# A change to a kernel

A Trainium2 kernel in Tile for eight cores. Each change is traced through the code before it is run; then its result is given, and at the end why.

## The inputs

From the reference program:

~~~python
D_MODEL = 1024
BATCH = 1
SEQ = 256
DEPTH = 1
DEC_BATCH = 1
DEC_SEQ = 1024
PAST_LEN = 512
GRID_W = 64
D_CONV = 512
CONV_WIDTH = 31
N_HEADS_NA = 8
HEAD_DIM = 64
D_ATTN = N_HEADS_NA * HEAD_DIM
NA_ROWS_MAX = 8
NA_COLS = 16
N_EXPERTS = 16
D_EXPERT = 2048
EC_CAPACITY = 2
N_MOD = 6
EPS = 1e-6
D_IN = 2 * D_CONV + 3 * D_ATTN + 2 * D_MODEL
kernel_name = "hybrid_conformer_natten_ec_diffusion_step"
_drawn_inputs = setup_float32
def setup_float32(seed: int = 0) -> dict:
    key = jax.random.key(0)
    ks = jax.random.split(key, 24)
    def nrm(k, shape, scale):
        return jax.random.normal(k, shape, jnp.float32) * scale
    L = DEPTH
    return {
        'x_prompt': nrm(ks[0], (BATCH, SEQ, D_MODEL), 1.0),
        'x_sample': nrm(ks[1], (DEC_BATCH, DEC_SEQ, D_MODEL), 1.0),
        'cache_ctx_k': nrm(ks[2], (DEC_BATCH, L, PAST_LEN, N_HEADS_NA, HEAD_DIM), 1.0),
        'cache_ctx_v': nrm(ks[3], (DEC_BATCH, L, PAST_LEN, N_HEADS_NA, HEAD_DIM), 1.0),
        'c': nrm(ks[4], (DEC_BATCH, D_MODEL), 1.0),
        'c_ctx': nrm(ks[5], (D_MODEL,), 1.0),
        'w_ada': nrm(ks[6], (L, D_MODEL, N_MOD * D_MODEL), 0.5 * D_MODEL ** -0.5),
        'b_ada': nrm(ks[7], (L, N_MOD * D_MODEL), 0.02),
        'norm1_g': 1.0 + nrm(ks[8], (L, D_MODEL), 0.02),
        'w_in': nrm(ks[9], (L, D_MODEL, D_IN), D_MODEL ** -0.5),
        'conv_dw_w': nrm(ks[10], (L, CONV_WIDTH, D_CONV), CONV_WIDTH ** -0.5),
        'conv_dw_b': nrm(ks[11], (L, D_CONV), 0.02),
        'conv_ln_g': 1.0 + nrm(ks[12], (L, D_CONV), 0.02),
        'conv_ln_b': nrm(ks[13], (L, D_CONV), 0.02),
        'w_conv_pw': nrm(ks[14], (L, D_CONV, D_MODEL), D_CONV ** -0.5),
        'na_rpb': nrm(ks[15], (L, N_HEADS_NA, 2 * NA_ROWS_MAX - 1, 2 * NA_COLS - 1), 0.1),
        'w_attn_o': nrm(ks[16], (L, D_ATTN, D_MODEL), D_ATTN ** -0.5),
        'w_out': nrm(ks[17], (L, D_MODEL, D_MODEL), D_MODEL ** -0.5),
        'norm2_g': 1.0 + nrm(ks[18], (L, D_MODEL), 0.02),
        'w_router': nrm(ks[19], (L, D_MODEL, N_EXPERTS), D_MODEL ** -0.5),
        'w_gate_e': nrm(ks[20], (L, N_EXPERTS, D_MODEL, D_EXPERT), D_MODEL ** -0.5),
        'w_up_e': nrm(ks[21], (L, N_EXPERTS, D_MODEL, D_EXPERT), D_MODEL ** -0.5),
        'w_down_e': nrm(ks[22], (L, N_EXPERTS, D_EXPERT, D_MODEL), D_EXPERT ** -0.5),
        'final_g': 1.0 + nrm(ks[23], (D_MODEL,), 0.02),
    }
def setup_float32(seed=0):
    import zlib
    import numpy as np
    out = dict(_drawn_inputs(seed))
    spreads = {}
    factors = {'cache_ctx_k': 6.553,
     'cache_ctx_v': 5.582,
     'norm1_g': 3.104,
     'conv_dw_b': 8.0,
     'conv_ln_g': 8.0,
     'conv_ln_b': 8.0,
     'na_rpb': 174.183,
     'norm2_g': 7.209,
     'final_g': 23.729}
    for name, (base, spread) in spreads.items():
        noise = np.random.default_rng([zlib.crc32(name.encode()), seed]).standard_normal(out[name].shape)
        drawn = base * np.exp(spread * noise) if base else spread * noise
        out[name] = __import__('jax').numpy.asarray(drawn.astype(out[name].dtype))
    for name, factor in factors.items():
        out[name] = (out[name] * factor).astype(out[name].dtype)
    return out
def setup_inputs():
    return {k: jnp.asarray(v).astype(jnp.bfloat16) for k, v in setup_float32(0).items()}
~~~

## The kernel

This version passes the check below. Parts that the changes do not touch are left out, as marked.

~~~python
import contextlib
import numpy as np
import concourse.bass as bass
import concourse.tile as tile
from concourse import mybir
from concourse.kernels.custom_comms.mesh import tile_mesh_allgather_device, tile_mesh_alltoall_device
F32 = mybir.dt.float32
BF = mybir.dt.bfloat16
HF = mybir.dt.float16
AF = mybir.ActivationFunctionType
ALU = mybir.AluOpType
AX = mybir.AxisListType
ALL = ("core_a", "core_b", "hbm")
GROUPS = [list(range(8))]
NEG = -1e30
EPS = 1e-6
def input_shard_spec():
    return {
        "cache_ctx_k": (None, None, None, ALL, None),
        "cache_ctx_v": (None, None, None, ALL, None),
        "w_ada": (None, None, ALL),
        "b_ada": (None, ALL),
        "conv_dw_w": (None, None, ALL),
        "conv_dw_b": (None, ALL),
        "na_rpb": (None, ALL, None, None),
        "w_gate_e": (None, ALL, None, None),
        "w_up_e": (None, ALL, None, None),
        "w_down_e": (None, ALL, None, None),
    }
def _constants():
    c = np.zeros((128, 736), np.float32)
    p = np.arange(128)
    c[:, 0:128] = np.eye(128)
    c[:, 128:256] = (p[:, None] < p[None, :])
    qc = p % 64
    cs = np.clip(qc - 8, 0, 48)
    kc = np.arange(64)
    ok = (kc[None, :] >= cs[:, None]) & (kc[None, :] < cs[:, None] + 16)
    c[:, 256:320] = np.where(ok, 0.0, NEG)
    for d in range(31):
        c[d, 320 + 78 - d] = 1.0
        c[d, 320 + 142 - d] = 1.0
    c[:, 520] = p
    c[:, 521] = p % 32
    c[:, 592:600] = 0.0
    c[:, 524:588] = np.concatenate([np.eye(64), np.eye(64)], 0)
    c[:, 600:728] = (p[:, None] % 32) == (p[None, :] % 32)
    return c
def kernel(tc: tile.TileContext, ins: dict, outs: list) -> None:
    nc = tc.nc
    V, S, G, T, Y = nc.vector, nc.scalar, nc.gpsimd, nc.tensor, nc.sync
    y_prompt, y_sample, state_k, state_v = outs
    top = contextlib.ExitStack()
    with top:
        wring = top.enter_context(tc.sbuf_pool(name="wring", bufs=3))
        keep = top.enter_context(tc.sbuf_pool(name="keep", bufs=1))
        pid_y = Y.partition_id()
        ctab = nc.inline_tensor(_constants())
        c32 = keep.tile([128, 736], F32, name="c32")
        Y.dma_start(c32[:, 0:128], ctab[:, 0:128])
        ident32 = c32[:, 0:128]
        iota = c32[:, 520:521]
        iota32 = c32[:, 521:522]
        identb = keep.tile([128, 128], BF, name="identb")
        V.tensor_copy(identb[:], ident32)
        identh = keep.tile([128, 128], HF, name="identh")
        V.tensor_copy(identh[:], ident32)
        trib = keep.tile([128, 128], BF, name="trib")
        onesb = keep.tile([128, 128], BF, name="onesb")
        V.memset(onesb[:], 1.0)
        onesh = keep.tile([128, 128], HF, name="onesh")
        V.memset(onesh[:], 1.0)
        iorow = keep.tile([128, 128], BF, name="iorow")
        G.iota(iorow[:], pattern=[[1, 128]], base=0, channel_multiplier=0, allow_small_or_imprecise_dtypes=True)
        epsc = keep.tile([128, 1], F32, name="epsc")
        V.memset(epsc[:], EPS)
        warm = keep.tile([128, 1], F32, name="warm")
        S.activation(warm[:], epsc[:], AF.Sqrt)
        def rsqrt(out, in_):
            n = out.shape[0]
            S.activation(out, in_, AF.Sqrt, bias=epsc[0:n])
            V.reciprocal(out, out)
        pb = contextlib.ExitStack()
        sB = pb.enter_context(tc.sbuf_pool(name="sB", bufs=1))
        sX = pb.enter_context(tc.sbuf_pool(name="sX", bufs=1, reuse_waits="tile"))
        pa = contextlib.ExitStack()
        sA = pa.enter_context(tc.sbuf_pool(name="sA", bufs=1))
        wada = sA.tile([128, 8, 768], BF, name="wada")
        Y.dma_start(wada[:, 0:2, :], ins["w_ada"][0, 0:256, :].rearrange("(k p) f -> p k f", p=128))
        VV = sB.tile([128, 1344], HF, name="VV")
        V.memset(VV[:], 0.0)
        rowsC = sA.tile([30, 128], BF, name="rowsC")
        S.dma_start(rowsC[0:8, :], ins["c"][0, :].rearrange("(a b) -> a b", a=8))
        S.dma_start(rowsC[8:16, :], ins["c_ctx"][:].rearrange("(a b) -> a b", a=8))
        S.dma_start(rowsC[16:24, :], ins["norm1_g"][0, :].rearrange("(a b) -> a b", a=8))
        S.dma_start(rowsC[24:30, :], ins["b_ada"][0, :].rearrange("(a b) -> a b", a=6))
        rpbr = sA.tile([15, 31], BF, name="rpbr")
        rowsW = sA.tile([32, 128], BF, name="rowsW")
        V.memset(rowsW[:], 0.0)
        xo_s = keep.tile([128, 1024], BF, name="xo_s")
        xo_p = sA.tile([32, 1024], BF, name="xo_p")
        xq_p = keep.tile([128, 256], BF, name="xq_p")
# ... lines 103 to 107 left out
        kc = sA.tile([128, 4, 64], BF, name="kc")
        vc = sB.tile([128, 4, 64], BF, name="vc")
        rowsL = sA.tile([16, 64], BF, name="rowsL")
# ... lines 111 to 115 left out
        wloc = sA.tile([128, 8, 320], BF, name="wloc")
        Y.dma_start(c32[:, 256:600], ctab[:, 256:600])
        bases = [1024, 1536, 0, 512, 2048]
        def load_wloc(js):
            for j in js:
                Y.dma_start(wloc[:, :, 64 * j:64 * j + 64],
                            ins["w_in"][0, :, bass.ds(pid_y * 64 + bases[j], 64)].rearrange("(k p) f -> p k f", p=128))
        load_wloc((2, 3, 0, 1))
        wr = keep.tile([128, 8, 16], BF, name="wrt")
        def loads_after(ap, name):
            t = keep.tile([ap.shape[0], 16], ap.dtype, name=name)
            d = Y.dma_start(t[:], ap)
            return tc.issue_after(d.ins)
        wg = [wring.tile([128, 8, 1024], BF, name="wr") for _ in range(2)]
        wo = [None, None]
        cb = sB.tile([128, 2, 16], F32, name="cb")
        psA = contextlib.ExitStack()
        pA = psA.enter_context(tc.psum_pool(name="pA", bufs=2))
        work = pa.enter_context(tc.sbuf_pool(name="work", bufs=2))
        ss = sA.tile([128, 2], F32, name="ss")
        V.memset(ss[:], 1.0)
        rstd = sA.tile([128, 2], F32, name="rstd")
        hTo = [sB.tile([128, 4, 160], HF, name=f"hTo{h}") for h in range(2)]
        hTg = [sB.tile([128, 4, 160], HF, name=f"hTg{h}") for h in range(2)]
        hT = [sA.tile([128, 8, 4, 160], HF, name=f"hT{h}") for h in range(2)]
        for i, x_ap, n in ((0, xo_s[:], 128), (1, xo_p[:], 32)):
            junk = work.tile([128, 1024], BF, name="junk", bufs=1)
# ... lines 143 to 145 left out
        for i, x_ap, n in ((0, xo_s[:], 128), (1, xo_p[:], 32)):
            xn = work.tile([128, 1024], HF, name="xn")
            V.tensor_scalar_mul(xn[0:n, :], x_ap, rstd[0:n, i:i + 1])
            pt = pA.tile([128, 8, n], HF, name=f"tr{i}", bufs=1)
# ... lines 150 to 156 left out
        ps = pA.tile([128, 30], BF, name="sm")
        T.transpose(ps[:], rowsC[:], identb[0:30, 0:30])
        cT = sA.tile([128, 30], F32, name="cT")
        V.tensor_copy(cT[:], ps[:])
        th = sA.tile([128, 16], F32, name="cth")
        with tc.issue_after(sq_.ins):
            S.activation(th[:], cT[:, 0:16], AF.Tanh, scale=0.5)
        scT = sA.tile([128, 2, 8], HF, name="scT")
        G.tensor_scalar(th[:], th[:], 0.5, 0.5, ALU.mult, ALU.add)
        G.tensor_tensor(scT[:].rearrange("p a b -> p (a b)"), th[:], cT[:, 0:16], ALU.mult)
        pm = pA.tile([128, 2, 6, 2], F32, name="mm", bufs=4)
        with tc.issue_after(lt.ins):
            for r_, ks in enumerate((range(0, 6), range(6, 8))):
                for m in range(6):
                    for k in ks:
                        T.matmul(pm[:, r_, m, :], wada[:, k, 128 * m:128 * m + 128], scT[:, :, k], start=(k == ks[0]), stop=(k == ks[-1]))
        mrow = sA.tile([128, 2, 6], F32, name="mrow")
# ... lines 174 to 176 left out
        modA = sB.tile([128, 8, 12], F32, name="modA")
        ps = pA.tile([128, 32], BF, name="sm")
        T.transpose(ps[:], rowsW[:], identb[0:32, 0:32])
        dwT = sB.tile([128, 32], F32, name="dwT")
        V.tensor_copy(dwT[:], ps[:])
        dwh = sA.tile([128, 32], HF, name="dwh")
        V.tensor_scalar_mul(dwh[:], ps[:], 0.5)
        dg = sB.tile([128, 16, 64], HF, name="dg")
        id2 = sA.tile([128, 64], HF, name="id2")
        V.tensor_copy(id2[:], c32[:, 524:588])
        ps = pA.tile([31, 15], BF, name="sm")
        T.transpose(ps[:], rpbr[:], identb[0:15, 0:15])
        rpbT = sA.tile([31, 16], BF, name="rpbT")
        V.memset(rpbT[:], 0.0)
        V.tensor_copy(rpbT[:, 0:15], ps[:])
        zb = sA.tile([31, 192], BF, name="zb")
        V.tensor_copy(zb[:], c32[0:31, 320:512])
        with tc.collective(replica_groups=GROUPS, shared_outs=[modA[:], hT[0][:], hT[1][:]], sems=3) as cc:
            inc = [cc.remote_dma_broadcast_einops(modA[:], mrow[:].rearrange("p c m -> p (c m)"), remote_sem=cc.sems[0], repeat="R p f -> S p R f")]
            inc += [cc.remote_dma_broadcast_einops(hT[h][:], hTo[h][:], remote_sem=cc.sems[1 + h], repeat="R p k f -> S p R k f") for h in range(2)]
            cc.wait_inc(cc.sems[0], inc[0], acquire=[modA[:]])
            for h in range(2):
                cc.wait_inc(cc.sems[1 + h], inc[1 + h], acquire=[hT[h][:]])
        BT = sB.tile([128, 15, 64], BF, name="BT")
        for hf in range(2):
            pbt = pA.tile([128, 32, 16], F32, name="sm")
# ... lines 203 to 208 left out
        with tc.issue_after(bl.ins):
            pw = pA.tile([128, 512], F32, name="sm")
            for k in range(5):
                wm_ = T.matmul(pw[:], identh[:], VV[:, 0:512], start=True, stop=True)
        dgi = V.tensor_tensor(dg[:], id2[:].unsqueeze(1).to_broadcast([128, 16, 64]),
                              dwh[:].rearrange("p (a b) -> p a b", b=2)[:, :, 0:1].to_broadcast([128, 16, 64]), ALU.mult)
        modT = sB.tile([128, 48, 2], F32, name="modT")
        a1 = sA.tile([128, 8, 2], F32, name="a1")
        mA = modA[:].rearrange("p r (c m) -> p r m c", c=2)
        with tc.issue_after(mr.ins), tc.issue_after(dgi.ins):
            V.tensor_copy(modT[:, 0:18, :].rearrange("p (r m) c -> p r m c", m=6), mA[:, 0:3])
        V.scalar_tensor_tensor(a1[:], modT[:, 8:16, :], 1.0, cT[:, 16:24].unsqueeze(2).to_broadcast([128, 8, 2]), ALU.add, ALU.mult)
        shh = sA.tile([128, 8, 2], HF, name="shh")
        V.tensor_copy(shh[:], modT[:, 0:8, :])
        wc = [sA.tile([128, 8, 320], HF, name=f"wc{cnd}") for cnd in range(2)]
        def weights(lo, hi):
            for cnd in range(2):
                for k in range(8):
                    wl = V.tensor_scalar_mul(wc[cnd][:, k, lo:hi], wloc[:, k, lo:hi], a1[:, k, cnd:cnd + 1])
            return wl
        wl = weights(0, 256)
        with tc.issue_after(wl.ins):
            V.tensor_copy(modT[:, 18:48, :].rearrange("p (r m) c -> p r m c", m=6), mA[:, 3:8])
        pbt = pA.tile([128, 2, 2], F32, name="sm")
        for u, o in enumerate((0, 128)):
            for k in range(8):
                T.matmul(pbt[:, u, :], wloc[:, k, o:o + 128], shh[:, k, :], start=(k == 0), stop=(k == 7))
        bT = sA.tile([128, 2, 2], F32, name="bT")
        S.copy(bT[:], pbt[:])
        bTh = sA.tile([128, 2], F32, name="bTh")
        S.mul(bTh[:], pbt[:, 1, :], 0.5)
        with loads_after(hT[1][0:1, 0, 0, 0:16], "lga"):
            load_wloc((4,))
            Y.dma_start(wr[:], ins["w_router"][0].rearrange("(k p) f -> p k f", p=128))
# ... lines 243 to 252 left out
        qk = sB.tile([128, 1280], HF, name="qk")
        qT = sB.tile([128, 1280], HF, name="qT")
        voff = [15, 527, 1069]
        def proj(pv, c, o, ks):
            for k in ks:
                t = hT[k // 4]
                if c < 2:
                    rhs, ov = t[:, 4 * c:4 * c + 4, k % 4, 0:128], pv[:, 0:512].rearrange("p (r t) -> p r t", r=4)
                else:
                    rhs, ov = t[:, :, k % 4, 128:160], pv[:, 0:256].rearrange("p (r t) -> p r t", r=8)
                mm = T.matmul(ov, wc[c // 2][:, k, o:o + 128], rhs, start=(k == 0), stop=(k == 7))
            return mm
        def vchunk(c, pv):
            n = 512 if c < 2 else 256
            tg = work.tile([64, 512], HF, name="tg")
            S.activation(tg[:, 0:n], pv[64:128, 0:n], AF.Tanh, scale=0.5, bias=bTh[64:128, c // 2:c // 2 + 1])
            V.tensor_scalar_add(tg[:, 0:n], tg[:, 0:n], 1.0)
            vs = V.scalar_tensor_tensor(VV[0:64, voff[c]:voff[c] + n], pv[0:64, 0:n], bT[0:64, 1, c // 2:c // 2 + 1], tg[:, 0:n], ALU.add, ALU.mult)
            G.tensor_copy(VV[64:128, voff[c] - 1:voff[c] - 1 + n], VV[0:64, voff[c]:voff[c] + n])
            return vs
        def qchunk(c, pq):
            n = 512 if c < 2 else 256
            V.tensor_scalar(qk[0:64, 512 * c:512 * c + n], pq[0:64, 0:n], bT[0:64, 0, c // 2:c // 2 + 1], 0.125, ALU.add, ALU.mult)
            S.activation(qk[64:128, 512 * c:512 * c + n], pq[64:128, 0:n], AF.Identity, bias=bT[64:128, 0, c // 2:c // 2 + 1])
            G.tensor_copy(qT[64:128, 512 * c:512 * c + n], qk[0:64, 512 * c:512 * c + n])
        ve = sB.tile([128, 8, 64], HF, name="ve")
        vo = sB.tile([128, 7, 64], HF, name="vo")
        kvp = sB.tile([128, 2, 128], BF, name="kvp")
        vph = sB.tile([128, 2, 64], HF, name="vph")
        xcv = sB.tile([64, 8, 160], HF, name="xcv")
        rcc = sB.tile([64, 8, 160], HF, name="rcc")
        def conv():
            pc = pA.tile([128, 512], F32, name="mm", bufs=4)
# ... lines 286 to 293 left out
            pc = pA.tile([128, 128], F32, name="mm", bufs=4)
# ... lines 295 to 301 left out
        mms = [pA.tile([128, 512], F32, name="mm", bufs=4) for _ in range(4)]
        for c in range(3):
            proj(mms[c], c, 128, lohi[0])
        pj = proj(mms[3], 0, 0, lohi[0])
        with tc.issue_after(pj.ins):
            for c in range(3):
                pj = proj(mms[c], c, 128, lohi[1])
                vs = vchunk(c, mms[c])
            proj(mms[3], 0, 0, lohi[1])
        with tc.issue_after(vs.ins):
            qchunk(0, mms[3])
        with tc.issue_after(pj.ins):
            hTp = sA.tile([128, 8, 256], HF, name="hTp")
            for h in range(2):
                G.tensor_copy(hTp[:, 4 * h:4 * h + 4, :].rearrange("p k (r t) -> p k r t", r=8), hT[h][:, :, :, 128:160].rearrange("p r k t -> p k r t"))
            pq = pA.tile([128, 512], F32, name="mm", bufs=4)
            pj = proj(pq, 1, 0, range(8))
            qchunk(1, pq)
        with tc.issue_after(vs.ins):
            weights(256, 320)
        brep = []
        for cnd in range(2):
            shr = work.tile([128, 8, 128], HF, name="shr")
            S.copy(shr[:], modT[:, 0:8, cnd:cnd + 1].to_broadcast([128, 8, 128]))
            pbr = pA.tile([128, 128], F32, name="sm")
            for k in range(8):
                T.matmul(pbr[:], shr[:, k, :], wloc[:, k, :].rearrange("p (a b) -> p a b", b=64)[:, 1:5:3, :], start=(k == 0), stop=(k == 7))
            br = sA.tile([128, 128], F32, name=f"brep{cnd}")
            S.copy(br[:], pbr[:])
            brep.append(br)
        pvt = pA.tile([128, 8, 64], F32, name="mm", bufs=4)
        for i in range(8):
# ... lines 334 to 338 left out
        pq = pA.tile([128, 512], F32, name="mm", bufs=4)
        proj(pq, 2, 0, range(8))
        qchunk(2, pq)
        pvp = pA.tile([128, 2, 128], F32, name="mm", bufs=4)
# ... lines 343 to 347 left out
        for cnd in range(2):
            shr = work.tile([128, 8, 128], HF, name="shr")
            G.tensor_copy(shr[:], modT[:, 24:32, cnd:cnd + 1].to_broadcast([128, 8, 128]))
            pcb = pA.tile([128, 16], F32, name="sm")
# ... lines 352 to 354 left out
        for k in range(8):
            for cnd, sl_ in ((0, slice(0, 128)), (1, slice(128, 160))):
                G.tensor_scalar(hTg[k // 4][:, k % 4, sl_], hTo[k // 4][:, k % 4, sl_], a1[:, k, cnd:cnd + 1], modT[:, k, cnd:cnd + 1], ALU.mult, ALU.add)
        V.tensor_copy(trib[:], c32[:, 128:256])
        ps = pA.tile([64, 512], BF, name="sm")
        for j in range(4):
            T.transpose(ps[:, 128 * j:128 * j + 128], kc[:, j, :], identb[:])
        kcT = sB.tile([64, 512], BF, name="kcT")
        S.copy(kcT[:], ps[:])
        ps = pA.tile([64, 16], BF, name="sm")
        T.transpose(ps[:], rowsL[:], identb[0:16, 0:16])
        lnT = keep.tile([64, 16], F32, name="lnT")
        V.tensor_scalar_mul(lnT[:], ps[:], 0.5)
        selb = keep.tile([2, 2, 128], BF, name="selb")
        V.tensor_copy(selb[:], c32[0:2, 0:2].unsqueeze(2).to_broadcast([2, 2, 128]))
        pmr = pA.tile([96, 128], F32, name="sm")
        T.transpose(pmr[:], modT[:].rearrange("p f c -> p (f c)"), ident32)
        modh = sA.tile([96, 128], HF, name="modh")
        S.copy(modh[:], pmr[:])
        sDR = top.enter_context(tc.tile_pool(name="sDR", bufs=1, space=bass.MemoryType.DRAM))
        mrows = sDR.tile([96, 128], HF, name="mrows")
        Y.dma_start(mrows[:], modh[:])
        mflat = mrows[:].rearrange("(a c) f -> c a f", c=2)
        with tc.issue_after(pj.ins):
            conv()
        tile_mesh_alltoall_device(tc, rcc[:], xcv[:], "R p S f -> S p R f", replica_groups=GROUPS)
        psA.close()
        pa.close()
        sC = pb.enter_context(tc.sbuf_pool(name="sC", bufs=1))
        EW = {}
        worder = [(nm, e, h) for e in range(2) for nm, h in (("w_gate_e", 0), ("w_up_e", 0), ("w_gate_e", 1), ("w_up_e", 1), ("w_down_e", 0), ("w_down_e", 1))]
        def load_expert(idx, pool):
            nm, e, h = worder[idx]
            t = pool.tile([128, 8, 1024], BF, name="wr")
            if nm == "w_down_e":
                src = ins[nm][0, e, 1024 * h:1024 * (h + 1), :]
            else:
                src = ins[nm][0, e, :, 1024 * h:1024 * (h + 1)]
            Y.dma_start(t[:], src.rearrange("(k p) f -> p k f", p=128))
            EW[nm, e, h] = t
        psB = contextlib.ExitStack()
# ... lines 396 to 400 left out
        xat = sB.tile([128, 8, 160], HF, name="xat")
        def attend(i):
            sm = i < 8
            q0 = 128 * i
            Sx = pS.tile([128, 1024], F32, name="S")
            st = []
            if sm:
                nk = 1024
                for a in range(2):
                    r = 2 * i + a
                    st.append(min(max(r - 4, 0), 8))
                for a in range(2):
                    lo, hi = 64 * a, 64 * a + 64
# ... lines 414 to 422 left out
            nm = wk.tile([128, 1], F32, name="nm")
            V.tensor_reduce(nm[:], Sx[:, 0:nk], AX.X, ALU.max, negate=True)
            p = wk.tile([128, 1024], HF, name="p")
            sm_ = wk.tile([128, 1], F32, name="sum")
            S.activation(p[:, 0:nk], Sx[:, 0:nk], AF.Exp, bias=nm[:], accum_out=sm_[:])
            rs = wk.tile([128, 1], F32, name="rs")
            V.reciprocal(rs[:], sm_[:])
            nb = nk // 128
            pt = pT.tile([128, 8, 128], HF, name="pt")
            for j in range(nb):
                T.transpose(pt[:, j, :], p[:, 128 * j:128 * j + 128], identh[:])
            pts = wk.tile([128, 8, 128], HF, name="pts")
            V.tensor_copy(pts[:, 0:nb], pt[:, 0:nb])
            po = pO.tile([128, 64], F32, name="po")
# ... lines 437 to 440 left out
                def vt(s, j):
                    return ve[:, s // 2 + j, :] if s % 2 == 0 else vo[:, s // 2 + j, :]
# ... lines 443 to 451 left out
            on = wk.tile([128, 64], HF, name="on")
            S.activation(on[:], po[:], AF.Copy, scale=rs[:])
            ot = pO.tile([128, 128], HF, name="po")
# ... lines 455 to 460 left out
        gat = sC.tile([128, 16, 160], HF, name="gat")
        def gates(fp):
            pg = pX.tile([128, 2, 160], F32, name="px")
            for u in range(2):
                f = 2 * fp + u
                for k in range(8):
                    T.matmul(pg[:, u, :], wg[f // 8][:, k, 128 * (f % 8):128 * (f % 8) + 128], hTg[k // 4][:, k % 4, :], start=(k == 0), stop=(k == 7))
            ga = gat[:, 2 * fp:2 * fp + 2, :]
            S.activation(ga, pg[:], AF.Tanh, scale=0.5)
            G.tensor_scalar(ga, ga, 0.5, 0.5, ALU.mult, ALU.add)
        rca = sC.tile([128, 8, 160], HF, name="rca")
        attend(0)
# ... lines 473 to 477 left out
        with loads_after(rcc[:, 0, 0:16], "lgb"):
            wm = [sX.tile([128, 4, 1024], BF, name=f"wm{u}", tag=f"wx{u}") for u in range(2)]
            wo = [sX.tile([128, 4, 1024], BF, name=f"wo{u}") for u in range(2)]
# ... lines 481 to 485 left out
            n2g = sC.tile([128, 1024], BF, name="n2g")
            Y.dma_start(n2g[:], ins["norm2_g"][0:1, :].to_broadcast([128, 1024]))
            fgb = keep.tile([128, 1024], BF, name="fgb")
            Y.dma_start(fgb[:], ins["final_g"][:].unsqueeze(0).to_broadcast([128, 1024]))
            n2gp = sC.tile([128, 256], BF, name="n2gp")
            fgp = keep.tile([128, 256], BF, name="fgp")
# ... lines 492 to 495 left out
            for m, nm in enumerate(("g1", "sh2", "sc2", "g2")):
                pool = keep if nm == "g2" else sC
                for cnd, w in ((0, 1024), (1, 256)):
                    t = pool.tile([128, w], HF, name=f"{nm}{cnd}")
# ... lines 500 to 507 left out
        for cnd, gn in ((0, n2g), (1, n2gp)):
            t = bc["sc2", cnd]
            G.tensor_tensor(t[:], t[:], gn[:], ALU.mult)
            G.tensor_tensor(t[:], t[:], gn[:], ALU.add)
        pmean = pX.tile([64, 160], F32, name="px")
        for r in range(8):
            T.matmul(pmean[:], onesh[0:64, 0:64], rcc[:, r, :], start=(r == 0), stop=(r == 7))
        mean = sC.tile([64, 160], F32, name="mean")
        S.mul(mean[:], pmean[:], 1.0 / 512)
        xc = sC.tile([64, 8, 160], F32, name="xc")
        G.tensor_tensor(xc[:], rcc[:], mean[:].unsqueeze(1).to_broadcast([64, 8, 160]), ALU.subtract)
        sq = sC.tile([64, 8, 160], HF, name="sq", tag="sq")
# ... lines 520 to 524 left out
        pvar = pX.tile([64, 160], F32, name="px")
        for r in range(8):
            T.matmul(pvar[:], onesh[0:64, 0:64], sq[:, r, :], start=(r == 0), stop=(r == 7))
        rv = sC.tile([64, 160], F32, name="rv")
        S.activation(rv[:], pvar[:], AF.Sqrt, bias=epsc[0:64], scale=0.5)
        V.reciprocal(rv[:], rv[:])
        G.tensor_tensor(xc[:], xc[:], rv[:].unsqueeze(1).to_broadcast([64, 8, 160]), ALU.mult)
        for r in range(8):
            G.tensor_scalar(xc[:, r, :], xc[:, r, :], lnT[:, r:r + 1], lnT[:, 8 + r:9 + r], ALU.mult, ALU.add)
        attend(5)
        gates(5)
# ... lines 536 to 539 left out
        xl, pl9 = attend(9)
        tile_mesh_alltoall_device(tc, rca[64:128], xat[64:128], "R p S f -> S p R f", replica_groups=GROUPS)
        tz = sC.tile([64, 8, 160], HF, name="tz")
        with tc.issue_after(xl.ins):
            S.activation(tz[:], xc[:], AF.Tanh)
        sl = sC.tile([64, 8, 160], HF, name="sl", tag="sq")
        V.scalar_tensor_tensor(sl[:], tz[:], 1.0, xc[:], ALU.add, ALU.mult)
        with tc.issue_after(pl9.ins):
            gates(7)
        kvall = keep.tile([128, 8, 2, 128], BF, name="kvall")
        tile_mesh_allgather_device(tc, kvall[:], kvp[:], "R p i f -> S p R i f", replica_groups=GROUPS)
        with loads_after(rca[64:128, 0, 0:16], "lg0"):
            load_expert(1, wring)
            load_expert(2, wring)
# ... lines 554 to 556 left out
        mT = sC.tile([128, 8, 160], HF, name="mT")
        fgs = (range(0, 3), range(3, 6), range(6, 8))
        pyq = pC.tile([128, 256], F32, name="pyq")
        py = pC.tile([128, 1024], F32, name="py")
        def out_proj(fs_):
            for f in fs_:
                for j in range(4):
                    T.matmul(pyq[32 * j:32 * j + 32, :], mT[:, f, 128:160], wo[f // 4][:, f % 4, 256 * j:256 * j + 256], start=(f == 0), stop=(f == 7), tile_position=(0, 32 * j), skip_group_check=True)
            for h in range(2):
                for f in fs_:
                    T.matmul(py[:, 512 * h:512 * h + 512], mT[:, f, 0:128], wo[f // 4][:, f % 4, 512 * h:512 * h + 512], start=(f == 0), stop=(f == 7))
        first = None
        blocks = [pC.tile([128, 3, 160], F32, name="pB_", bufs=2)]
        T.matmul(blocks[0][:, 0, :], wm[0][64:128, 0, 0:128], rca[64:128, 0, :], start=True, stop=False)
        fb = T.matmul(blocks[0][:, 0, :], wm[0][64:128, 1, 0:128], rca[64:128, 1, :], start=False, stop=False)
        with tc.issue_after(fb.ins):
            for gi, fs_ in enumerate(fgs):
                g0, gn = fs_[0], len(fs_)
                pA_ = pC.tile([128, 3, 160], F32, name="pA_", bufs=2)
                pB_ = blocks[0] if gi == 0 else pC.tile([128, 3, 160], F32, name="pB_", bufs=2)
# ... lines 577 to 581 left out
                ta = wk.tile([128, 3, 160], F32, name="ta")
                tb = wk.tile([128, 3, 160], F32, name="tb")
                V.tensor_tensor(ta[:, 0:gn], pA_[:, 0:gn], gat[:, g0:g0 + gn, :], ALU.mult)
                V.tensor_tensor(tb[:, 0:gn], pB_[:, 0:gn], gat[:, 8 + g0:8 + g0 + gn, :], ALU.mult)
                V.tensor_tensor(mT[:, g0:g0 + gn, :], ta[:, 0:gn], tb[:, 0:gn], ALU.add)
                if gi > 0:
                    out_proj(fgs[gi - 1])
            out_proj(fgs[2])
        ss2 = sC.tile([128, 4], F32, name="ss2")
        rs2 = sC.tile([128, 2], F32, name="rs2")
        b4 = sC.tile([128, 128], F32, name="b4")
        G.tensor_copy(b4[:], c32[:, 600:728])
        x2, h2, ht, htT, pl = {}, {}, {}, {}, {}
        h2p = keep.tile([32, 1024], HF, name="h2p")
        h2T = sC.tile([128, 8, 160], HF, name="h2T", tag="sq")
        afT = keep.tile([16, 3, 160], BF, name="afT")
        aff = keep.tile([128, 2, 16], F32, name="aff")
        for cnd, w, src in ((1, 256, pyq), (0, 1024, py)):
            xx = keep.tile([128, w], F32, name=f"x2_{cnd}")
            ht[cnd] = wk.tile([128, w], HF, name=f"ht{cnd}", bufs=1)
            jk = wk.tile([128, 1024], BF, name="jk", bufs=1)
            hw = 256 if cnd else 512
            for h in range(w // hw):
                hs_ = slice(hw * h, hw * h + hw)
                V.tensor_tensor(xx[:, hs_], src[:, hs_], bc["g1", cnd][:, hs_], ALU.mult)
                V.tensor_tensor(xx[:, hs_], xx[:, hs_], (xo_s if cnd == 0 else xq_p)[:, hs_], ALU.add)
                V.tensor_tensor(ht[cnd][:, hs_], xx[:, hs_], bc["sc2", cnd][:, hs_], ALU.mult)
                S.activation(jk[:, hs_], xx[:, hs_], AF.Square, scale=1.0 / 32, accum_out=ss2[:, 2 * cnd + h:2 * cnd + h + 1])
                pt = pC.tile([128, 4, 128], HF, name="pA_", bufs=2)
# ... lines 611 to 618 left out
            pl[cnd] = pC.tile([128, 16], F32, name="pB_", bufs=2)
# ... lines 620 to 624 left out
            else:
                pss = pC.tile([128, 1], F32, name="pA_", bufs=2)
                T.matmul(pss[:], b4[:], ss2[:, 2:3], start=True, stop=True)
                rsqrt(rs2[:, 1:2], pss[:])
            lg = wk.tile([128, 16], F32, name="lg")
            V.scalar_tensor_tensor(lg[0:n], pl[cnd][0:n, :], rs2[0:n, cnd:cnd + 1], cb[0:n, cnd, :], ALU.mult, ALU.add)
            nm = wk.tile([128, 1], F32, name="nm")
            V.tensor_reduce(nm[0:n], lg[0:n, :], AX.X, ALU.max, negate=True)
            ex = wk.tile([128, 16], F32, name="ex")
            sm_ = wk.tile([128, 1], F32, name="sum")
            S.activation(ex[0:n], lg[0:n, :], AF.Exp, bias=nm[0:n], accum_out=sm_[0:n])
            rs = wk.tile([128, 1], F32, name="rs")
# ... lines 637 to 639 left out
            a3 = wk.tile([128, 3, 16], BF, name="a3")
# ... lines 641 to 645 left out
            pa3 = pC.tile([16, 3, 128], BF, name="pB_", bufs=2)
# ... lines 647 to 650 left out
        for cnd, w in ((1, 256), (0, 1024)):
            hh = keep.tile([128, w], HF, name=f"h2_{cnd}")
            V.scalar_tensor_tensor(hh[:], ht[cnd][:], rs2[:, cnd:cnd + 1], bc["sh2", cnd][:], ALU.mult, ALU.add)
            h2[cnd] = hh
        for j in range(4):
            G.tensor_copy(h2p[:, 256 * j:256 * j + 256], h2[1][32 * j:32 * j + 32, :])
        psC.close()
        pb.close()
        sD = top.enter_context(tc.sbuf_pool(name="sD", bufs=1, reuse_waits="tile"))
        aR = sD.tile([2, 8, 480], BF, name="aR")
        hs = sD.tile([128, 8, 1024], HF, name="hs", tag="hs")
        hp = sD.tile([128, 2, 1024], HF, name="hp")
        with tc.collective(replica_groups=GROUPS, shared_outs=[aR[:], hs[:], hp[:]], sems=2) as cc:
            i0 = cc.remote_dma_broadcast_einops(aR[:], afT[:].rearrange("p a b -> p (a b)"), remote_sem=cc.sems[0], rearrange="R (S a) c -> S a R c")
            i1 = cc.remote_dma_broadcast_einops(hs[:], h2[0][:], remote_sem=cc.sems[1], repeat="R p f -> S p R f")
            i2 = cc.remote_dma_broadcast_einops(hp[:], h2p[:].rearrange_multi_partition("(p q) f -> p q f", q=2), remote_sem=cc.sems[1], repeat="R p q f -> S (R p) q f")
            cc.wait_inc(cc.sems[0], i0, acquire=[aR[:]])
            cc.wait_inc(cc.sems[1], i1 + i2, acquire=[hs[:], hp[:]])
        sE = top.enter_context(tc.sbuf_pool(name="sE", bufs=1, reuse_waits="tile"))
        wk2 = top.enter_context(tc.sbuf_pool(name="wk2", bufs=2, reuse_waits="tile"))
        wring2 = top.enter_context(tc.sbuf_pool(name="wring2", bufs=3, reuse_waits="tile"))
        with loads_after(aR[:, 0, 0:16], "lg1"):
            for idx in range(3, 12):
                load_expert(idx, wring2 if (idx // 3) % 2 else wring)
# ... lines 675 to 678 left out
        aP = sE.tile([2, 3, 256], BF, name="aP")
        for u in range(3):
            G.tensor_copy(aP[:, u, :].rearrange("p (b r a) -> p r b a", b=2, r=8), aRv[:, :, u, 128:160].rearrange("p r (a b) -> p r b a", b=2))
        at = sE.tile([128, 10, 2], F32, name="at")
        behind = sE.tile([128, 10], F32, name="behind")
        G.iota(behind[:, 0:8], pattern=[[-128, 8]], base=1023, channel_multiplier=-1, allow_small_or_imprecise_dtypes=True)
        G.iota(behind[:, 8:10], pattern=[[-128, 2]], base=255, channel_multiplier=-1, allow_small_or_imprecise_dtypes=True)
        def columns(lo, hi):
            pat = pR.tile([128, 8, 2], F32, name="pr")
            for i in range(lo, hi):
                for u in range(3):
                    l = aRv[:, i, u, 0:128] if i < 8 else aP[:, u, 128 * (i - 8):128 * (i - 8) + 128]
                    T.matmul(pat[:, i - lo, :], l, identb[0:2, 0:2], start=(u == 0), stop=(u == 2))
            V.tensor_copy(at[:, lo:hi, :], pat[:, 0:hi - lo, :])
        def ranks(e):
            Ab = sE.tile([128, 1280], F32, name="Ab")
            CC = [sE.tile([128, 4, 1024], BF, name=f"CC{h}") for h in range(2)]
            C = [CC[j // 4][:, j % 4, :] for j in range(8)]
            CP = [sE.tile([128, 256], BF, name=f"CP{j}") for j in range(2)]
            acc = sE.tile([128, 20], F32, name="acc")
            G.memset(acc[:, 10:20], 0.0)
            def diag(j):
                lo = 128 * j
                V.scalar_tensor_tensor(C[j][:, lo:lo + 128], Ab[:, lo:lo + 128], at[:, j, e:e + 1], trib[:], ALU.is_le, ALU.mult, accum_out=acc[:, j:j + 1])
            def rest(j, lo, hi):
                V.tensor_scalar(C[j][:, lo:hi], Ab[:, lo:hi], at[:, j, e:e + 1], None, ALU.is_le)
            for c in range(3):
                pab = pE.tile([128, 512], F32, name="pab")
# ... lines 707 to 718 left out
                elif c == 1:
# ... lines 720 to 722 left out
                    for j in range(5):
                        jn = wk2.tile([128, 1024], BF, name="jn", bufs=1)
# ... lines 725 to 729 left out
                else:
                    if e == 0:
                        columns(8, 10)
                    for j in range(2):
                        V.scalar_tensor_tensor(CP[j][:, 0:128], Ab[:, 1024 + 128 * j:1152 + 128 * j], at[:, 8 + j, e:e + 1], trib[:], ALU.is_le, ALU.mult, accum_out=acc[:, 8 + j:9 + j])
                    V.tensor_scalar(CP[0][:, 128:256], Ab[:, 1152:1280], at[:, 8, e:e + 1], None, ALU.is_le, ALU.add, accum_out=acc[:, 18:19])
            if e == 0:
                with tc.issue_after(lp.ins):
                    for k in range(17):
                        pw = pE.tile([128, 2, 160], F32, name="pgu")
                        lp = T.matmul(pw[:], onesb[:], xo_s[:, 0:320].rearrange("p (a b) -> p a b", a=2), start=True, stop=True)
            prk = pR.tile([128, 10], F32, name="pr")
            with tc.issue_after(lp.ins):
                for i in range(8):
                    for j in range(i + 1):
# ... lines 745 to 748 left out
            t1 = sE.tile([128, 10], F32, name="t1")
            V.tensor_tensor(t1[:], behind[:], acc[:, 0:10], ALU.subtract)
            V.tensor_tensor(t1[:], t1[:], acc[:, 10:20], ALU.subtract)
            rk = sE.tile([128, 10], F32, name=f"rk{e}")
            V.tensor_tensor(rk[:], prk[:], t1[:], ALU.add)
            OH = sE.tile([128, 8, 128], HF, name=f"OH{e}")
            for i in range(8):
                V.tensor_scalar(OH[:, i, :], iorow[:], rk[:, i:i + 1], None, ALU.is_equal)
            OHn = wk2.tile([128, 2, 32], HF, name="OHn")
# ... lines 758 to 761 left out
        xe = [sE.tile([128, 8, 160], HF, name=f"xe{e}") for e in range(2)]
        def gather(e):
            rk, OH, OHn = rinfo[e]
            for d in range(8):
                pgx = pE.tile([128, 160], F32, name="pab")
                for i in range(8):
                    T.matmul(pgx[:, 0:128], hs[:, i, 128 * d:128 * d + 128], OH[:, i, :], start=(i == 0), stop=(i == 7))
                for q in range(2):
                    T.matmul(pgx[:, 128:160], hp[:, q, 128 * d:128 * d + 128], OHn[:, q, :], start=(q == 0), stop=(q == 1))
                if d % 2 == 0:
                    S.copy(xe[e][:, d, :], pgx[:])
                else:
                    V.tensor_copy(xe[e][:, d, :], pgx[:])
        ye, yp = [], []
        hids = []
        def gate_up(e, fps):
            if len(hids) <= e:
                hids.append(sE.tile([128, 16, 160], BF, name="hid"))
            hid = hids[e]
            for f in fps:
                pgu = pE.tile([128, 2, 160], F32, name="pgu")
                for u, nm in enumerate(("w_gate_e", "w_up_e")):
                    w = EW[nm, e, f // 8]
                    for k in range(8):
                        T.matmul(pgu[:, u, :], w[:, k, 128 * (f % 8):128 * (f % 8) + 128], xe[e][:, k, :], start=(k == 0), stop=(k == 7))
                sg = wk2.tile([128, 160], F32, name="sg")
                S.activation(sg[:], pgu[:, 0, :], AF.Silu)
                V.tensor_tensor(hid[:, f, :], sg[:], pgu[:, 1, :], ALU.mult)
        yall = {}
        yalp = {}
        pf = {}
        def down(e):
            hid = hids[e]
            pyp = pE.tile([128, 256], F32, name="pyp", bufs=1)
            py = pE.tile([128, 1024], F32, name="py", bufs=1)
            yt = []
            for h in range(2):
# ... lines 799 to 801 left out
                t = sE.tile([128, 512], BF, name=f"ye{e}{h}")
                (S.copy if h == 0 else V.tensor_copy)(t[:], py[:, 512 * h:512 * h + 512])
                yt.append(t)
            for f in range(16):
                w = EW["w_down_e", e, f // 8]
                for j in range(4):
                    T.matmul(pyp[32 * j:32 * j + 32, :], hid[:, f, 128:160], w[:, f % 8, 256 * j:256 * j + 256], start=(f == 0), stop=(f == 15), tile_position=(0, 32 * j), skip_group_check=True)
            ytp = sE.tile([128, 256], BF, name=f"yp{e}")
            V.tensor_copy(ytp[:], pyp[:])
            yalp[e] = sE.tile([128, 8, 256], BF, name="yalp0") if e == 0 else sD.tile([128, 8, 256], BF, name="yalp1", tag="hp")
            if e == 0:
                for h in range(2):
                    yall[e, h] = sE.tile([128, 8, 512], BF, name=f"yall{e}{h}", tag=f"CC{h}")[:]
            else:
                ya = sD.tile([128, 2, 8, 512], BF, name="ya1", tag="hs")
                for h in range(2):
                    yall[e, h] = ya[:, h]
            outs_ = [yall[e, 0], yall[e, 1], yalp[e][:]]
            with tc.collective(replica_groups=GROUPS, shared_outs=outs_, sems=3) as cc:
                inc = [cc.remote_dma_broadcast_einops(o, src[:], remote_sem=cc.sems[n], repeat="R p f -> S p R f") for n, (o, src) in enumerate(zip(outs_, yt + [ytp]))]
                for n in range(3):
                    cc.wait_inc(cc.sems[n], inc[n], acquire=[outs_[n]])
        def combine(e, h):
            if e == 0:
                pf[h] = pE.tile([128, 512], F32, name="pab")
            for r in range(8):
                T.matmul(pf[h][:], OHS[r // 4][:, 2 * (r % 4) + e, :], yall[e, h][:, r, :], start=(e == 0 and r == 0), stop=(e == 1 and r == 7))
        def combine_p(e):
            if e == 0:
                pf["p"] = pR.tile([128, 256], F32, name="pr")
            for r in range(8):
                for j in range(4):
                    T.matmul(pf["p"][32 * j:32 * j + 32, :], OHP[32 * j:32 * j + 32, 2 * r + e, :], yalp[e][32 * j:32 * j + 32, r, :], start=(e == 0 and r == 0), stop=(e == 1 and r == 7), tile_position=(32 * j, 32 * j), skip_group_check=True)
        OHS = []
        OHP = sE.tile([128, 16, 32], BF, name="OHP")
        def exchange_ranks():
            rkx = sE.tile([128, 8, 2], F32, name="rkx")
            rkxp = sE.tile([128, 2, 2], F32, name="rkxp")
            for e in range(2):
                G.tensor_copy(rkx[:, :, e], rinfo[e][0][:, 0:8])
                G.tensor_copy(rkxp[:, :, e], rinfo[e][0][:, 8:10])
            rkr = sE.tile([128, 8, 2], F32, name="rkr")
            rkrp = sE.tile([32, 8, 2], F32, name="rkrp")
            with tc.collective(replica_groups=GROUPS, shared_outs=[rkr[:], rkrp[:]], sems=2) as cc:
                i0 = cc.remote_dma_broadcast_einops(rkr[:], rkx[:], remote_sem=cc.sems[0], rearrange="R p S f -> S p R f")
                i1 = cc.remote_dma_broadcast_einops(rkrp[:].rearrange_multi_partition("(p q) r f -> p q r f", q=2), rkxp[:], remote_sem=cc.sems[1], rearrange="R (S p) q f -> S p q R f")
                cc.wait_inc(cc.sems[0], i0, acquire=[rkr[:]])
                cc.wait_inc(cc.sems[1], i1, acquire=[rkrp[:]])
            return rkr, rkrp
        def scatter_mats():
            rkr, rkrp = rkrs
            rv_ = rkr[:].rearrange("p r e -> p (r e)")
            rvp = rkrp[:].rearrange("p r e -> p (r e)")
            for hf in range(2):
                ptw = pR.tile([128, 8, 128], BF, name="pr")
                for i in range(8):
                    x = 8 * hf + i
                    og = wk2.tile([128, 128], BF, name="og")
                    V.tensor_scalar(og[:], iorow[:], rv_[:, x:x + 1], aff[:, 0, x:x + 1], ALU.is_equal, ALU.mult)
                    T.transpose(ptw[:, i, :], og[:], identb[:])
                OHS.append(sE.tile([128, 8, 128], BF, name=f"OHS{hf}", tag=f"OH{hf}"))
                S.copy(OHS[hf][:], ptw[:])
            ptq = pR.tile([128, 16, 32], BF, name="pr")
            for x in range(16):
                og = wk2.tile([128, 128], BF, name="og")
                V.tensor_scalar(og[0:32, :].rearrange("p (j s) -> p j s", j=4), iorow[0:32, 0:32].unsqueeze(1).to_broadcast([32, 4, 32]), rvp[:, x:x + 1], aff[0:32, 1, x:x + 1], ALU.is_equal, ALU.mult)
                T.transpose(ptq[:, x, :], og[0:32, :], identb[0:32, 0:32])
            S.copy(OHP[:], ptq[:])
        gather(0)
        gate_up(0, range(4))
        rinfo.append(ranks(1))
        rkrs = exchange_ranks()
        gate_up(0, range(4, 16))
        gather(1)
        down(0)
        gate_up(1, range(0, 8))
        scatter_mats()
        gate_up(1, range(8, 16))
        combine_p(0)
        combine(0, 0)
        combine(0, 1)
        down(1)
        ss3 = sE.tile([128, 4], F32, name="ss3")
        rs3 = sE.tile([128, 2], F32, name="rs3")
        x3a = sE.tile([128, 1280], F32, name="x3a", tag="Ab")
        x3 = x3a[:, 0:1024]
        x3p = x3a[:, 1024:1280]
        jk = wk2.tile([128, 1024], BF, name="jk2", bufs=1)
        for h in range(2):
            combine(1, h)
            xs = x3[:, 512 * h:512 * h + 512]
            V.tensor_tensor(xs, pf[h][:], bc["g2", 0][:, 512 * h:512 * h + 512], ALU.mult)
            V.tensor_tensor(xs, xs, x2[0][:, 512 * h:512 * h + 512], ALU.add)
            S.activation(jk[:, 512 * h:512 * h + 512], xs, AF.Square, scale=1.0 / 32, accum_out=ss3[:, h:h + 1])
        combine_p(1)
        V.tensor_tensor(ss3[:, 3:4], ss3[:, 0:1], ss3[:, 1:2], ALU.add)
        rsqrt(rs3[:, 0:1], ss3[:, 3:4])
        fin = []
        for h in range(2):
            ff = sE.tile([128, 512], BF, name=f"fin{h}", tag=f"ye0{h}")
            V.scalar_tensor_tensor(ff[:], x3[:, 512 * h:512 * h + 512], rs3[:, 0:1], fgb[:, 512 * h:512 * h + 512], ALU.mult, ALU.mult)
            fin.append(ff)
        V.tensor_tensor(x3p, pf["p"][:], bc["g2", 1][:], ALU.mult)
        V.tensor_tensor(x3p, x3p, x2[1][:], ALU.add)
        S.activation(jk[:, 0:256], x3p, AF.Square, scale=1.0 / 32, accum_out=ss3[:, 2:3])
        pss = pE.tile([128, 1], F32, name="pyp", bufs=1)
        T.matmul(pss[:], c32[:, 600:728], ss3[:, 2:3], start=True, stop=True)
        rsqrt(rs3[:, 1:2], pss[:])
        finp = sE.tile([128, 256], BF, name="finp")
        V.scalar_tensor_tensor(finp[:], x3p, rs3[:, 1:2], fgp[:], ALU.mult, ALU.mult)
        psE.close()
        fs = [sE.tile([128, 8, 512], BF, name=f"fs{h}", tag=f"CC{h}") for h in range(2)]
        fp_ = sE.tile([128, 8, 256], BF, name="fp_", tag="yalp0")
        outs_ = [fs[0], fs[1], fp_]
        with tc.collective(replica_groups=GROUPS, shared_outs=[o[:] for o in outs_], sems=3) as cc:
            inc = [cc.remote_dma_broadcast_einops(o[:], src[:], remote_sem=cc.sems[n], repeat="R p f -> S p R f") for n, (o, src) in enumerate(zip(outs_, [fin[0], fin[1], finp]))]
            for n in range(3):
                cc.wait_inc(cc.sems[n], inc[n], acquire=[outs_[n][:]])
        for i in range(2):
            Y.dma_start(state_k[0, 0, 128 * i:128 * i + 128], kvall[:, :, i, 0:64])
            Y.dma_start(state_v[0, 0, 128 * i:128 * i + 128], kvall[:, :, i, 64:128])
        for h in range(2):
            Y.dma_start(y_sample[0, :, 512 * h:512 * h + 512].rearrange("(r p) d -> p r d", p=128), fs[h][:])
        for j in range(4):
            Y.dma_start(y_prompt[0, :, 256 * j:256 * j + 256].rearrange("(r p) d -> p r d", p=32), fp_[32 * j:32 * j + 32])
~~~

## The check

Each version is built for the chip and then run in the instruction-level simulator with its race detector on. The run must end, and the outputs must be finite and agree with the reference within bounds. A version can fail by a data race, a semaphore race, a deadlock, NaN or inf, wrong values, a read of memory that it has not written, or a refusal by the build. The simulator fills memory that was never written with NaN and refuses most reads of bytes that still belong to an earlier tile. Tile gives a tile its slot at its first write; tiles of one tag take their slots in the order in which the code first writes them, while other ready work may be reordered; a deadlock over slots is found when the kernel is built. The race detector takes semaphore waits and drains, with what follows from them, as order. Queue order serves between TensorE's matmuls and transposes, except in the row-tile case below; on another engine it does not order a compute instruction's write after an earlier compute instruction's read, whatever the distance. It also counts as data races, when nothing orders them, two engines on one PSUM bank and 32-partition quadrant, reads included; two matmuls from different row tiles of one tiling mode into one bank and quadrant; and two Pool instructions in which different Q7 cores both read or both write the same 16 partitions, the cores being counted from each operand's start partition. A wait on an engine's compute instruction covers its earlier compute instructions. Most reads of SBUF or PSUM bytes last written under another tensor's name are refused, padding included.

## Change 1, to the kernel above

~~~diff
--- before.py
+++ after.py
@@ -3,6 +3,8 @@
 import concourse.bass as bass
 import concourse.tile as tile
 from concourse import mybir
+from concourse.libnrt import PhysicalAddress, logical_to_physical_core_id
+from concourse.kernels.custom_comms.operand import get_peer_info
 from concourse.kernels.custom_comms.mesh import tile_mesh_allgather_device, tile_mesh_alltoall_device
 F32 = mybir.dt.float32
 BF = mybir.dt.bfloat16
@@ -896,11 +898,8 @@
         combine_p(1)
         V.tensor_tensor(ss3[:, 3:4], ss3[:, 0:1], ss3[:, 1:2], ALU.add)
         rsqrt(rs3[:, 0:1], ss3[:, 3:4])
-        fin = []
-        for h in range(2):
-            ff = sE.tile([128, 512], BF, name=f"fin{h}", tag=f"ye0{h}")
-            V.scalar_tensor_tensor(ff[:], x3[:, 512 * h:512 * h + 512], rs3[:, 0:1], fgb[:, 512 * h:512 * h + 512], ALU.mult, ALU.mult)
-            fin.append(ff)
+        fin = sE.tile([128, 1024], BF, name="fin")
+        V.scalar_tensor_tensor(fin[:], x3, rs3[:, 0:1], fgb[:], ALU.mult, ALU.mult)
         V.tensor_tensor(x3p, pf["p"][:], bc["g2", 1][:], ALU.mult)
         V.tensor_tensor(x3p, x3p, x2[1][:], ALU.add)
         S.activation(jk[:, 0:256], x3p, AF.Square, scale=1.0 / 32, accum_out=ss3[:, 2:3])
@@ -910,17 +909,26 @@
         finp = sE.tile([128, 256], BF, name="finp")
         V.scalar_tensor_tensor(finp[:], x3p, rs3[:, 1:2], fgp[:], ALU.mult, ALU.mult)
         psE.close()
-        fs = [sE.tile([128, 8, 512], BF, name=f"fs{h}", tag=f"CC{h}") for h in range(2)]
+        fs = sD.tile([128, 8, 1024], BF, name="fs", tag="hs")
         fp_ = sE.tile([128, 8, 256], BF, name="fp_", tag="yalp0")
-        outs_ = [fs[0], fs[1], fp_]
-        with tc.collective(replica_groups=GROUPS, shared_outs=[o[:] for o in outs_], sems=3) as cc:
-            inc = [cc.remote_dma_broadcast_einops(o[:], src[:], remote_sem=cc.sems[n], repeat="R p f -> S p R f") for n, (o, src) in enumerate(zip(outs_, [fin[0], fin[1], finp]))]
-            for n in range(3):
-                cc.wait_inc(cc.sems[n], inc[n], acquire=[outs_[n][:]])
+        outs_ = [fs, fp_]
+        with tc.collective(replica_groups=GROUPS, shared_outs=[o[:] for o in outs_], sems=2) as cc:
+            for arm in tc.SwitchCoreId([mybir.EngineType.Pool]):
+                me = arm.logical % 8
+                first = logical_to_physical_core_id(arm.logical - me, arm.node_id_4)
+                to = get_peer_info(arm.pa, PhysicalAddress.from_phys(first, node_id=arm.node_id_4))
+                for n, (o, src) in enumerate(zip(outs_, (fin, finp))):
+                    cc.remote_dma(o[:, me, :], src[:], remote_sem=cc.sems[n], pid=to.peer_pid, routing_id=to.peer_routing_id, dma_engine_mask=to.peer_dma_mask)
+                if me == 0:
+                    total = sum(
+                        get_peer_info(PhysicalAddress.from_phys(logical_to_physical_core_id(arm.logical + r, arm.node_id_4), node_id=arm.node_id_4), arm.pa).peer_dma_mask.bit_count()
+                        for r in range(8))
+                    for n in range(2):
+                        cc.wait_inc(cc.sems[n], total, acquire=[outs_[n][:]])
         for i in range(2):
             Y.dma_start(state_k[0, 0, 128 * i:128 * i + 128], kvall[:, :, i, 0:64])
             Y.dma_start(state_v[0, 0, 128 * i:128 * i + 128], kvall[:, :, i, 64:128])
         for h in range(2):
-            Y.dma_start(y_sample[0, :, 512 * h:512 * h + 512].rearrange("(r p) d -> p r d", p=128), fs[h][:])
+            Y.dma_start(y_sample[0, :, 512 * h:512 * h + 512].rearrange("(r p) d -> p r d", p=128), fs[:, :, 512 * h:512 * h + 512])
         for j in range(4):
             Y.dma_start(y_prompt[0, :, 256 * j:256 * j + 256].rearrange("(r p) d -> p r d", p=32), fp_[32 * j:32 * j + 32])
~~~

### Trace

1. Hunks in order.
 - Imports: `PhysicalAddress`, `logical_to_physical_core_id` and `get_peer_info` are added.
 - `fin`: two `[128, 512]` BF tiles on tags `ye00` and `ye01` become one `[128, 1024]` BF tile on its own tag `fin` in sE, written by one VectorE instruction.
 - `fs`: two sE tiles on tags `CC0` and `CC1` become one `[128, 8, 1024]` BF tile in sD on tag `hs`. `fp_` stays on `yalp0`.
 - The collective: three broadcasts and three waits become, per core-id arm on Pool, two `cc.remote_dma` calls to one core, with two semaphores. The waits stand under `if me == 0`.
 - The stores: `y_sample` reads `fs[:, :, 512 * h:512 * h + 512]`. The `y_prompt` and state stores are unchanged.

2. The `fin` instruction. `x3 = x3a[:, 0:1024]` is F32, `rs3[:, 0:1]` a `[128, 1]` scalar and `fgb` a `[128, 1024]` BF tile. All start at partition 0 in SBUF, so the operands share a start quadrant and the output shape matches.
 Are both halves of x3 written first? The loop over h=0 and h=1 writes columns 0..511 and 512..1023, then `rsqrt(rs3[:, 0:1], ss3[:, 3:4])` follows from both sums. fgb was loaded by `Y.dma_start(fgb[:], ...)`. All are tracked tile accesses, and every byte has a writer under its own name.

3. Space. `fin` takes 1024 * 2 = 2048 bytes per partition that previously came from the `ye00` and `ye01` slots, which remain for `ye0h`. `fs` takes 8 * 1024 * 2 = 16384 bytes on `hs`. That tag already holds `hs` at 8 * 1024 * 2 = 16384 and `ya1` at 2 * 8 * 512 * 2 = 16384, so it does not grow. The CC slots stay at 4 * 1024 * 2 = 8192 each for `CC{h}` and `yall0h`. Net growth is 2 KiB. Pools and tiles in omitted lines prevent a full total, so this stays a small risk.

4. Slot order on tag `hs` with bufs=1. The order of first writes is `hs`, `ya1`, `fs`. Does a reader of `ya1` come after `fs`? Its readers are `combine(1, 0)` and `combine(1, 1)`, matmuls over `yall[1, h][:, r, :]`. Both precede the x3 arithmetic, which precedes `fin`, which is the source of the send. The release of `ya1` therefore depends on nothing later than `fs`, so no slot cycle is visible. For `fp_`, the readers of `yalp0` end with `combine_p(0)`, also earlier.

5. Could a remote write hit core 0 while its `combine(1, h)` still reads `ya1`? Both tiles are listed in `shared_outs`, and the group is all eight cores. The collective's ready signals exist so that peers wait for the destination. Nothing printed removes `shared_outs`, so that ordering is retained on the receiving core.

6. Index trace of the sends. With `me = arm.logical % 8` and `first` the physical id of logical core `arm.logical - me`:
 - me=0: `first` is core 0 itself. `fs[:, 0, :]`, `[128, 1024]`, receives `fin`, and `fp_[:, 0, :]`, `[128, 256]`, receives `finp`.
 - me=3: the target is again core 0, with `fs[:, 3, :]` and `fp_[:, 3, :]`.
 - me=7: the target is core 0, slot 7.
 Shapes match and dtypes are BF on both sides, so there is no cast. On core 0 the eight sends cover r = 0..7 of both tiles completely. On core 3 or core 7, no send names that core as destination.

7. Semaphore counts. On the me=0 arm, `total` sums `peer_dma_mask.bit_count()` over r = 0..7, each evaluated from sender r to `arm.pa`. Each `cc.sems[n]` receives one DMA per sender. Is the count one per participating engine? The Trainium skill's DMA page says each participating engine's last descriptor posts +1, and that a completion can be padded to the full count for ordinary DMAs; it does not say what this remote call posts. The expression matches the mask passed as `dma_engine_mask`, one semaphore per transfer kind, so no two transfers that differ in tile share a count. It appears consistent, with the helper's details unseen. Cores 1..7 receive no increments and execute no wait, so no wait starves there.

8. Stores after the collective on core 0. `y_sample` with h=0 reads columns 0..511 of all eight rows and h=1 columns 512..1023; the destination `(r p) d -> p r d` is `[128, 8, 512]`, which matches. `y_prompt` with j=0 reads `fp_[0:32]`, with j=3 `fp_[96:128]`, each `[32, 8, 256]`. The wait with `acquire=[outs_[n][:]]` on that arm precedes the dependent SP DMA through Tile's tracking. Core 0 gets right data.

9. Are the same stores guarded on the other cores? The last lines sit outside `for arm in tc.SwitchCoreId(...)` and outside `if me == 0`. So cores 1..7 also execute `Y.dma_start(y_sample[...], fs[:, :, 512 * h:512 * h + 512])` and the `fp_` stores. Who writes `fs` there? Take core 3. Its own send goes to core 0's `fs[:, 3, :]`; step 6 showed that no peer sends to core 3; no memset or local copy touches `fs` or `fp_`. The old code used `remote_dma_broadcast_einops`, which filled these tiles on every core.

10. What do the bytes hold on core 3? The `hs` slot was last filled by the `down(1)` collective under the name `ya1`, and the `yalp0` slot by the `down(0)` collective under the name `yalp0`. The store at h=0 reads `fs` columns 0..511 in all eight rows, none written under `fs`. The check refuses most reads of bytes last written under another tensor's name. Might `acquire` count as a write there? On core 3's arm no `wait_inc` is issued, and listing a tile in `shared_outs` moves no data. This is not a race that depends on timing: no writer exists on any schedule.

11. Could it pass because only core 0's output is compared? That would excuse wrong values on core 3, but not the read itself, provided the simulator runs all eight cores, which the cross-core collectives require. Were the read tolerated, other cores' outputs would hold expert results instead of the final tensor, which is finite and wrong only if they are compared. The state stores read `kvall`, which the earlier allgather fills on every core, so those remain sound.

12. Weighing. The `fin` merge, the slot reuse and core 0's gather hold in the printed code. The helper's increment count and the 2 KiB growth are lesser uncertainties. The certain fault is that seven cores store `fs` and `fp_` without any write into them, from slots that still carry the data of `ya1` and `yalp0`. The forecast is a refused read of another tile's bytes at the final stores on a core other than the first.

Verdict before the run: it reads memory that it has not written, or goes out of bounds (chance of passing: 17 in 100).

### Result

The version read memory that it had not written, or went out of bounds.

~~~text
concourse.bass_interp.WorkerFailure: Worker process crashed during simulation: 2 (exit code 1), 3 (exit code 1), 4 (exit code 1), 5 (exit code 1), 6 (exit code 1), 7 (exit code 1), 8 (exit code 1)
Worker 2 raised RuntimeError: Attempt to read data for sbuf tensor fs_3446 (id: 348) accessed memory that's potentially conflicting with
- ya1_3363 (line 818, id: 341)
(The other workers' errors are in this exception's `raised`, and on stderr.)
~~~

## Trying a fix

Steps 9 and 10 found it: workers 2 to 8 are the cores without senders, fs_3446 is the tile stored to y_sample, ya1_3363 the slot's earlier owner on tag hs. A repair can confine the fs and fp_ stores to the receiving core; filling the tiles elsewhere would undo the gather.

~~~diff
--- before.py
+++ after.py
@@ -929,6 +929,8 @@
             Y.dma_start(state_k[0, 0, 128 * i:128 * i + 128], kvall[:, :, i, 0:64])
             Y.dma_start(state_v[0, 0, 128 * i:128 * i + 128], kvall[:, :, i, 64:128])
-        for h in range(2):
-            Y.dma_start(y_sample[0, :, 512 * h:512 * h + 512].rearrange("(r p) d -> p r d", p=128), fs[:, :, 512 * h:512 * h + 512])
-        for j in range(4):
-            Y.dma_start(y_prompt[0, :, 256 * j:256 * j + 256].rearrange("(r p) d -> p r d", p=32), fp_[32 * j:32 * j + 32])
+        for arm in tc.SwitchCoreId([mybir.EngineType.Pool]):
+            if arm.logical % 8 == 0:
+                for h in range(2):
+                    G.dma_start(y_sample[0, :, 512 * h:512 * h + 512].rearrange("(r p) d -> p r d", p=128), fs[:, :, 512 * h:512 * h + 512])
+                for j in range(4):
+                    G.dma_start(y_prompt[0, :, 256 * j:256 * j + 256].rearrange("(r p) d -> p r d", p=32), fp_[32 * j:32 * j + 32])
~~~

Only core 0 then reads fs and fp_, after the join and so after the largest announced count; the seven refused reads vanish. The stores move to Pool because the switch covers that engine. New risks are the empty arms and local DMAs inside a switch. The larger one is that y_sample and y_prompt stay unwritten on cores 1 to 7, which fails if every core's outputs are compared. Space does not change. Chance of passing: 60 in 100.

The patched version passed the check.

The pass confirms guarding the stores, which cures the fault; it was not run on a chip. It also shows that unwritten `y_sample` and `y_prompt` on seven cores do not fail the check. The stores leave SP for Pool, in a second switch that nothing outside can interleave with. "the cores without senders" must be read as the cores that no send names: all eight cores send. "would undo the gather" is false of a local memset.

## Why change 1 failed

The deciding rule, that most reads of bytes last written under another tensor's name are refused, is the check's. Before the change `remote_dma_broadcast_einops` filled `fs` and `fp_` on every core, so the unguarded stores had a writer everywhere.

On a chip the seven cores would store stale expert results into their own outputs. Whether that hurts depends on whether anything reads those copies, which no printed line says. Not run on a chip.

The trace in hindsight. The forecast was right, by the real cause, which steps 9 and 10 found.

One statement is false, in step 7: "Cores 1..7 receive no increments and execute no wait". As called here, `cc.wait_inc` executes nothing at its own line on any core; it only declares the count, and later accesses of the acquired tiles wait for it. An access after the join waits for the largest total over the arms, so in the failing version the stores wait for `total` on cores 1..7 too, and the join pads the counts of those arms up to it. The conclusion that no wait starves there is true, but by this padding and not for the reason that step 7 gives. The result agrees: the read was reached and refused.

The patched version keeps `total` and the 2 KiB growth unchanged, so both doubts close for the check. Step 3 leaned on omitted lines for space.

To carry over. When a broadcast to all cores becomes a send to one, list every later read of the destination and check that, on each core where it runs, either the send or a local write has filled the bytes under the destination's name.
